# A change to a kernel

A Trainium2 kernel in raw Bass. Each change is traced through the code before it is run; then its result is given, and at the end why.

## The inputs

From the reference program:

~~~python
D_MODEL = 1024
BATCH = 1
SEQ = 512
DEPTH = 2
DEC_BATCH = 8
DEC_SEQ = 1
PAST_LEN = 4096
PAGE_SIZE = 128
N_MIXERS = 2
N_A_LAYERS = (DEPTH + 1) // 2
N_B_LAYERS = DEPTH // 2
D_CONV = D_MODEL
CONV_A_W = 3
D_RNN = D_MODEL
N_RG_BLOCKS = 8
RG_BLOCK = D_RNN // N_RG_BLOCKS
CONV_B_W = 4
RG_C = 8.0
N_GROUPS = 4
EXP_PER_GROUP = 8
N_EXPERTS = N_GROUPS * EXP_PER_GROUP
TOP_K = 2
D_EXPERT = 512
MOE_BLOCK = 128
ALPHA = (2.0 * DEPTH) ** 0.25
BETA = (8.0 * DEPTH) ** -0.25
LN_EPS = 1e-5
kernel_name = "hybrid_shortconv_rglru_hmoe_step"
~~~

## The kernel

This version passes the check below. Parts that the changes do not touch are left out, as marked.

~~~python
from contextlib import ExitStack
import concourse.bass as bass
from concourse import mybir
F32 = mybir.dt.float32
BF16 = mybir.dt.bfloat16
I32 = mybir.dt.int32
ALU = mybir.AluOpType
ACT = mybir.ActivationFunctionType
AX = mybir.AxisListType.X
P = 128
D = 1024
KT = D // P
SEQ = 512
DEC = 8
T = SEQ + DEC
TT = 104
NT = T // TT
LAST = SEQ - (NT - 1) * TT
HALF = T // 2
DEPTH = 2
# ... lines 21 to 25 left out
GROUPS = 4
EPG = 8
NE = GROUPS * EPG
TOPK = 2
FE = 512
FT = FE // P
FH = FE // 2
ROWS = 64
CAP = 48
OVER = T * TOPK // CAP
NBLK = NE + OVER
MAXQ = -(-T // CAP) - 1
RING = 9
# ... lines 39 to 44 stand in the diff
R_SB = R_WA + WA
R_H = R_SB + DEC * (WB - 1)
R_WB = R_H + DEC
R_BB = R_WB + WB
# ... lines 49 to 55 stand in the diff
POS_OUT = (POS_IN[0] + U_IN[0], POS_IN[1] + U_IN[1])
POS_EXP = (POS_OUT[0] + U_OUT, POS_OUT[1] + U_OUT)
UNROLL = 3
# ... lines 59 to 62 left out
PAIR = (0, 1, 2, 3, 0, 1, 2, 0)
NC = GROUPS + NE
TRIPS = (NE - HEAD - 1) // UNROLL
TAIL = range(HEAD + TRIPS * UNROLL, NE)
def ring_slot(pos):
    return pos % RING
# ... lines 69 to 78 left out
def build(nc, a, outs):
    y_prompt, y_sample, na_p, na_s, nb_p, nb_s, nh_p, nh_s = outs
    with ExitStack() as ctx:
        def sb(name, shape, dt=F32):
            return ctx.enter_context(nc.sbuf_tensor(name, shape, dt))
        def sem(name):
            return ctx.enter_context(nc.semaphore(name))
# ... lines 86 to 99 stand in the diff
        new_cols = sb("new_cols", [P, KT, 20])
        before = sb("before", [TT, TT], BF16)
        ones = sb("ones", [TT, TT], BF16)
# ... lines 103 to 116 stand in the diff
        xT = A[:, :].rearrange("p (k t) -> p k t", k=KT)
        hT = Bt[:, :].rearrange("p (k t) -> p k t", k=KT)
        xtok = C[:TT, 0:NT * D].rearrange("p (i d) -> p i d", i=NT)
# ... lines 120 to 133 stand in the diff
            for s in shape[1:]:
# ... lines 135 to 149 left out
        oh = route([TT, TOPK, NT, NE])
        s5 = route([TT, 16, NT])
        ohtok = route([TT, TOPK, NT, NE])
# ... lines 153 to 158 left out
        rowhot = route([TT, TOPK * NT, CAP])
        rowover = route([TT, TOPK * NT, CAP])
# ... lines 161 to 170 stand in the diff
        hidT = C[:, 5 * D + FH:5 * D + FH + FT * ROWS]
        yo = [A[:, 3 * D + KT * ROWS:4 * D], Bt[:, 7 * 512:8 * 512], C[:, 5 * D + 512:6 * D]]
# ... lines 173 to 180 stand in the diff
        act_c = sem("act_c")
# ... lines 182 to 184 left out
        loaded = sems("loaded", RING)
        first_in = sems("first_in", 2)
        freed = sem("freed")
        L = range(DEPTH)
# ... lines 189 to 206 left out
        gb_in = sem("gb_in")
# ... lines 208 to 212 left out
        xn_done = sem("xn_done")
        x1_out = sem("x1_out")
        mean_ok = sem("mean_ok")
        sq2_ok = sem("sq2_ok")
# ... lines 217 to 220 left out
        final_out = sem("final_out")
        g_mul = [sem(f"g_mul{l}") for l in L]
        v_mul = [sem(f"v_mul{l}") for l in L]
# ... lines 224 to 229 stand in the diff
        gex_ok = sem("gex_ok")
# ... lines 231 to 234 left out
        hot_ok = sem("hot_ok")
        idx_mm = sem("idx_mm")
        idx_ok = [sem(f"idx_ok{l}") for l in L]
# ... lines 238 to 245 left out
        y_act = [sem(f"y_act{l}") for l in L]
        h_mm = [sem(f"h_mm{l}") for l in L]
        h_sb = [sem(f"h_sb{l}") for l in L]
        y_out = sems("y_out", UNROLL)
        v_cur = [sem(f"v_cur{l}") for l in L]
# ... lines 251 to 257 left out
        v_y = [sem(f"v_y{l}") for l in L]
        v_ya = [sem(f"v_ya{l}") for l in L]
# ... lines 260 to 269 stand in the diff
        gates = [a["moe_w_gate"][l].rearrange("e (p k) f -> e p (k f)", k=KT) for l in L]
        ups = [a["moe_w_up"][l].rearrange("e (p k) f -> e p (k f)", k=KT) for l in L]
# ... lines 272 to 277 stand in the diff
        block = ctx.enter_context(nc.Block())
        @block.sync
        def _(sp):
            def room(pos, off=0):
                if pos >= RING:
                    sp.wait_ge(freed, pos - RING + 1 + off)
            def expert(l, pos, e, off=0):
                for u, w in enumerate((gates, ups, downs)):
# ... lines 286 to 288 left out
                    sp.dma_start(out, w[l][e]).then_inc(loaded[s], 16)
            def input_unit0(c):
# ... lines 291 to 296 stand in the diff
            def input_unit1(m):
                pos = POS_IN[1] + m
                room(pos)
                for j in range(2):
                    out = ring[:, ring_slot(pos), :].rearrange("p (k j q) -> p k j q", k=KT, j=2)
                    sp.dma_start(out[:, :, j, :], w_in1[:, :, j, m, :]).then_inc(loaded[ring_slot(pos)], 16)
            def prompt_in(i):
                sp.dma_start(xtok[:, i, :], a["x_prompt"][0, i * TT:(i + 1) * TT, :]).then_inc(x_in[i], 16)
            prompt_in(0)
            prompt_in(1)
            sp.dma_start(xtok[:LAST, NT - 1, :], a["x_prompt"][0, SEQ - LAST:, :]).then_inc(x_in[NT - 1], 16)
# ... lines 308 to 310 left out
            for l in L:
                if l == 0:
                    for c in range(1, KT):
# ... lines 314 to 325 stand in the diff
                    out = ring[:, ring_slot(pos), :].rearrange("p (k n) -> p k n", k=KT // 2)
                    sp.dma_start(out, w_out[l][:, u * KT // 2:(u + 1) * KT // 2, :]).then_inc(loaded[ring_slot(pos)], 16)
# ... lines 328 to 333 stand in the diff
                    for j in range(UNROLL):
                        expert(l, POS_EXP[l] + 3 * (HEAD + j), i * UNROLL + (HEAD + j), i * (3 * UNROLL))
                for e in TAIL:
                    expert(l, POS_EXP[l] + 3 * e, e)
                sp.wait_ge(idx_ok[l], 2)
                n_over = sp.value_load(over_i[0:1, OVER:OVER + 1], min_val=0, max_val=OVER)
                with sp.If(n_over > 0):
                    sp.wait_ge(y_mm[l], NE)
                    with sp.Fori(0, n_over) as o:
                        sp.wait_ge(v_y[l], o + 1)
                        e = sp.value_load(over_i[0:1, bass.ds(o, 1)], min_val=0, max_val=NE - 1)
                        for u, w in enumerate((gates, ups, downs)):
                            out = ring[:, u, :] if u < 2 else ring[:, u, :].rearrange("p (m n) -> p m n", m=FT)
# ... lines 347 to 352 stand in the diff
            def step(ins):
                n[0] += 1
# ... lines 355 to 361 stand in the diff
            pool.affine_select(out=before[:, :], in_=before[:, :], compare_op=ALU.is_gt, fill=0.0,
                               base=0, pattern=[[1, TT]], channel_multiplier=-1).then_inc(consts, 1)
            pool.memset(ones[:, :], 1.0).then_inc(consts, 1)
            pool.memset(half_neg[:, :], -0.5).then_inc(consts, 1)
            pool.memset(ones_f[:, :], 1.0).then_inc(consts, 1)
            pool.memset(wr[:, :, NC:], 1.0).then_inc(consts, 1)
            pool.iota(iota[:, :], pattern=[[1, max(CAP, NBLK)]], base=0, channel_multiplier=0,
                      allow_small_or_imprecise_dtypes=True).then_inc(consts, 1)
            pool.iota(thr[:, :], pattern=[[CAP, MAXQ]], base=CAP, channel_multiplier=0,
# ... lines 371 to 386 stand in the diff
                        out=xg[e % UNROLL][:CAP], out_offset=None, in_=x1_dram[l],
# ... lines 388 to 426 stand in the diff
                for k in range(KT):
                    mm = pe.matmul(bank, lhs(k), rhs(k), start=(k == 0), stop=(k == KT - 1))
# ... lines 429 to 431 left out
            def first_turn(i):
                pe.wait_ge(x_in[i], 16 if i < NT - 1 else 32)
                if i == NT - 1:
                    pe.wait_ge(setup_dve, 1)
# ... lines 436 to 442 stand in the diff
                return mm
# ... lines 444 to 446 left out
            def conv_product(c, j, n, hf, first=False):
                s = ring_slot(c)
# ... lines 449 to 455 stand in the diff
            pe.wait_ge(setup_dve, NT)
# ... lines 457 to 459 left out
            conv_product(0, 1, 0, 1).then_inc(mm_in[0], 1)
# ... lines 461 to 469 stand in the diff
            conv_product(0, 0, 2, 0)
# ... lines 471 to 481 left out
            def input_product(c, jj, hf):
# ... lines 483 to 485 left out
                col = (1 - jj) * 2 * P + (c % 2) * P
# ... lines 487 to 491 left out
            def out_part(l, m, lo, hi, free=False):
# ... lines 493 to 500 stand in the diff
                return mm
            for l in L:
# ... lines 503 to 592 left out
                for j in range(NT):
# ... lines 594 to 611 stand in the diff
                        mm = pe.transpose(ps[:, 0, k * ROWS:(k + 1) * ROWS], xv[:, k, :], ident[:ROWS, :ROWS])
                        if free and k == 0:
                            mm.then_inc(freed, 1)
                    mm.then_inc(done, 1)
                def project(u, slot, free, prior=True):
                    for k in range(KT):
                        for hf in range(2):
                            col = k * FE + hf * FH
# ... lines 620 to 703 left out
        def _(act):
            n = [0]
            def step(ins):
                n[0] += 1
                ins.then_inc(act_c, 1)
                act.wait_ge(act_c, n[0])
            def rows_in(r, k, src):
                act.dma_start(rowt[r:r + k, :], src).then_inc(row_in, 16)
# ... lines 712 to 716 left out
            rows_in(R_SB, DEC * 3, a["state_conv_b"][0].rearrange("b w d -> (b w) d"))
            rows_in(R_H, DEC, a["state_h"][0])
# ... lines 719 to 736 stand in the diff
                return v.rearrange("p (a b) -> p a b", a=2)
            def banks(pair):
                return ps[:, 2 * pair:2 * pair + 2, :HALF]
            for c in range(KT):
                act.wait_ge(mm_in[0], 3 * c + 1)
# ... lines 742 to 752 stand in the diff
# ... lines 753 to 755 left out
                        act.activation(halves(tmp[2]), banks(2), ACT.Sigmoid,
                                       bias=feat[:, c, R_GA:R_GA + 1]).then_inc(sig_ok, 1)
                        act.wait_ge(mm_gate, 2 * c + 2)
                        act.activation(halves(tmp[3]), banks(3), ACT.Sigmoid,
                                       bias=feat[:, c, R_GX:R_GX + 1]).then_inc(sig_ok, 1)
# ... lines 761 to 807 left out
# ... lines 808 to 815 stand in the diff
                act.wait_ge(gsh_ok, l + 1)
                act.activation(gex, gsh, ACT.Exp).then_inc(gex_ok, 1)
# ... lines 818 to 827 stand in the diff
                    act.activation(gated, ps[:, 1, :FH], ACT.Silu).then_inc(silu_ok[l], 1)
                    act.wait_ge(y_mm[l], e + 1)
                    j = e0 % UNROLL
# ... lines 831 to 845 stand in the diff
                with act.Fori(0, TRIPS) as i:
                    for j in range(UNROLL):
# ... lines 848 to 850 left out
                act.wait_ge(idx_ok[l], 2)
                n_over = act.value_load(over_i[0:1, OVER:OVER + 1], min_val=0, max_val=OVER)
                with act.If(n_over > 0):
                    all_rows_out(act, l)
                    with act.Fori(0, n_over) as o:
                        act.wait_ge(v_gu[l], o + 1)
# ... lines 857 to 869 stand in the diff
                    act.activation(xk[i], xk[i], ACT.Identity, bias=stat[:, 4, i:i + 1],
                                   scale=stat[:, 3, i:i + 1]).then_inc(xn_done, 1)
                def into_xT(i):
                    act.wait_ge(turned2, i + 1)
# ... lines 874 to 897 stand in the diff
        def _(dve):
            n = [0]
            def step(ins):
                n[0] += 1
                ins.then_inc(dve_c, 1)
                dve.wait_ge(dve_c, n[0])
            def tsc(out, x, s1, op, s2=None, op1=None):
                return dve.tensor_scalar(out, x, s1, s2, op, op1) if op1 else dve.tensor_scalar(out, x, s1, None, op)
            tt, stt = dve.tensor_tensor, dve.scalar_tensor_tensor
            for n_, i in enumerate(FIRST_ORDER):
                dve.wait_ge(setup_mm, n_ + 1)
# ... lines 909 to 915 stand in the diff
            step(tsc(spx[:, 3, :], lam, -1.0, ALU.mult))
# ... lines 917 to 952 left out
            for c in range(KT):
# ... lines 954 to 961 left out
# ... lines 962 to 969 stand in the diff
            for l in L:
                if l == 1:
                    R, I, DEC_A, TH, G1 = tmp[2], tmp[3], tmp[4], tmp[5], tmp[8]
                    dve.wait_ge(xn_done, 2 * NT)
# ... lines 974 to 1014 left out
                def add_square(m):
# ... lines 1016 to 1019 left out
                    else:
                        dve.memset(stat[:, 7, :], 0.0).then_inc(zsum_ok, 1)
                for m in range(KT):
                    dve.wait_ge(out_mm, KT * l + m + 1)
# ... lines 1024 to 1038 stand in the diff
                    return ps[:TT, 6, 200 + c * NC:200 + (c + 1) * NC].unsqueeze(1).broadcast_to([TT, NT, NC])
# ... lines 1040 to 1043 left out
                tsc(stat[:, 2, :], stat[:, 2, :], 0.0, ALU.max, LN_EPS, ALU.add).then_inc(var_ok, 1)
# ... lines 1045 to 1052 left out
                def v10(k):
                    return s10[:, k, :]
                def over(v, n_):
                    return v.unsqueeze(2).broadcast_to([TT, NT, n_])
# ... lines 1057 to 1088 left out
                tt(rowhot, over10(v10(1), CAP), iota[:, :CAP].unsqueeze(1).broadcast_to([TT, TOPK * NT, CAP]),
                   ALU.is_equal).then_inc(hot_ok, 1)
                step(dve.tensor_copy(cnt, ps[:TT, 7, NT * NE:(NT + 1) * NE]))
# ... lines 1092 to 1099 stand in the diff
                dve.wait_ge(e_ok, l + 1)
# ... lines 1101 to 1111 left out
                def overflow():
# ... lines 1113 to 1115 left out
                    step(stt(v10(7), v10(2), float(NE - 1), v10(3), ALU.add, ALU.add))
# ... lines 1117 to 1136 stand in the diff
                def turned_rows(done, half, ready, v):
                    dve.wait_ge(done, v)
                    tt(xgT, ps[:, 0, :KT * ROWS].rearrange("p (k t) -> p k t", k=KT),
                       gb[:, 2 * l, :].unsqueeze(2).broadcast_to([P, KT, ROWS]), ALU.mult).then_inc(half, 1)
                    dve.wait_ge(half, v)
                    tt(xgT, xgT, gb[:, 2 * l + 1, :].unsqueeze(2).broadcast_to([P, KT, ROWS]), ALU.add).then_inc(ready, 1)
# ... lines 1143 to 1177 left out
                with dve.If(n_over > 0):
                    dve.wait_ge(y_mm[l], NE)
                    with dve.Fori(0, n_over) as o:
# ... lines 1181 to 1185 left out
                        dve.wait_ge(v_out[l], o * 32 + 32)
                    dve.memset(stat[:, 7, :], 0.0).then_inc(over_done[l], 1)
# ... lines 1188 to 1198 stand in the diff
                    dve.wait_ge(sq2_ok, NT * l + i + 1)
                    tsc(st(2, i), st(6, i), LN_EPS, ALU.add).then_inc(var_ok, 1)
                def scaling(i):
                    dve.wait_ge(rstd_ok, n2 + i + 1)
                    tt(st(4, i), st(1, i), st(3, i), ALU.mult).then_inc(norm_ok, 1)
                def into_xT(i):
# ... lines 1205 to 1218 stand in the diff
                    if 1 <= i <= NT:
                        variance(i - 1)
# ... lines 1221 to 1232 stand in the diff
    import numpy as np
# ... lines 1234 to 1241 left out
    outs = [nc.dram_tensor(f"out_{i}", list(s), F32, kind="ExternalOutput").ap() for i, s in enumerate(_OUTS)]
# ... lines 1243 to 1245 left out
~~~

## The check

Each version is built for the chip and then run in the instruction-level simulator with its race detector on. The run must end, and the outputs must be finite and agree with the reference within bounds. A version can fail by a data race, a semaphore race, a deadlock, NaN or inf, wrong values, a read of memory that it has not written, or a refusal by the build. The simulator fills memory that was never written with NaN and refuses most reads of bytes that still belong to an earlier tile.

## Change 1, to the kernel above

~~~diff
--- before.py
+++ after.py
@@ -39,6 +39,7 @@
 SLOT = KT * FE
 BIG = 1.0e30
 NOROW = 4096
+NODEST = 8192
 WA, WB = 3, 4
 R_SA = 0
 R_WA = R_SA + DEC * (WA - 1)
@@ -49,7 +50,11 @@
 R_GA = R_BB + 1
 R_GX = R_GA + 1
 R_LAM = R_GX + 1
-NROW = R_LAM + 1
+R_G1 = R_LAM + 1
+R_B1 = R_G1 + DEPTH
+R_G2 = R_B1 + DEPTH
+R_B2 = R_G2 + 1
+NROW = R_B2 + 1
 U_IN = (KT, KT // 2 + 1)
 U_OUT = 2
 POS_IN = (0, U_IN[0] + U_OUT + 3 * NE)
@@ -86,14 +91,15 @@
         def sems(name, n):
             return [sem(f"{name}{i}") for i in range(n)]
         x1_dram = [nc.dram_tensor(f"x1_{l}", [T, D], F32).ap() for l in range(DEPTH)]
-        rows_dram = nc.dram_tensor("yrows", [NBLK * CAP, D], F32).ap()
+        rows_dram = nc.dram_tensor("yrows", [T, TOPK, D], F32).ap()
+        half_rows = rows_dram.rearrange("t k (h n) -> (t k h) n", h=2)
         ring = sb("ring", [P, RING, SLOT])
         A = sb("A", [P, KT * T])
         Bt = sb("Bt", [P, KT * T])
         C = sb("C", [P, 6 * D])
         feat = sb("feat", [P, KT, NROW])
         wr = sb("wr", [P, KT, NC + 1])
-        gb = sb("gb", [P, 6, KT])
+        gb = sb("gb", [P, 2 * DEPTH, KT])
         ident = sb("ident", [P, P])
         conv0 = sb("conv0", [P, DEPTH, KT, DEC])
         spx = sb("spx", [P, 6, KT])
@@ -103,14 +109,14 @@
         iota = sb("iota", [TT, max(CAP, NBLK)])
         thr = sb("thr", [TT, MAXQ])
         tokid = sb("tokid", [TT, NT])
+        destid = sb("destid", [TT, TOPK, NT])
         rev = sb("rev", [TT, NE])
         ones_f = sb("ones_f", [TT, NE])
         unused = sb("unused", [TT, DEPTH])
         half_neg = sb("half_neg", [TT, NT])
         wts = sb("wts", [TT, TOPK * NT])
-        slot_i = sb("slot_i", [TT, TOPK * NT], I32)
         idx = sb("idx", [CAP, NBLK], I32)
-        cur = sb("cur", [CAP, 1], I32)
+        cur = sb("cur", [CAP, 3], I32)
         over_i = sb("over_i", [1, OVER + 1], I32)
         stat = sb("stat", [TT, 8, NT])
         ps = ctx.enter_context(nc.psum_tensor("ps", [P, 8, 512], F32))
@@ -120,14 +126,14 @@
         rowt = Bt[:NROW, 0:D]
         tmp = [C[:, i * T:(i + 1) * T] for i in range(9)]
         pad = C[:, 9 * T:10 * T + WB - 1]
-        zero = Bt[:, 3 * D:4 * D]
         xk = [C[:TT, i * D:(i + 1) * D] for i in range(NT)]
         sq, sq_sum = C[:, T:2 * T], C[:, 0:T]
         wb = C[:, 2 * T:2 * T + KT * NC].rearrange("p (k c) -> p k c", k=KT)
         new_rows = C[:20, 5 * D:6 * D]
         gain, shift = Bt[:TT, 0:D], Bt[:TT, D:2 * D]
-        picks = [[[v[:TT, (2 * i + k) * D:(2 * i + k + 1) * D] for k in range(TOPK)] for i in range(2)]
-                 for v in (Bt, A)]
+        spare = [ring[:TT, ring_slot(POS_EXP[1] + u), v * 2 * D:(v + 1) * 2 * D] for u in range(2) for v in range(2)]
+        picks = [[v.rearrange("t (k d) -> t k d", k=TOPK) for v in (*spare, last)]
+                 for last in (Bt[:TT, 0:2 * D], A[:TT, 0:2 * D])]
         rt = [0]
         def route(shape):
             n = 1
@@ -161,10 +167,13 @@
         blkhot = route([TT, TOPK * NT, OVER])
         big8 = route([TT, NE, MAXQ])
         prod = route([TT, TOPK, NT * NE])
+        ohdest = ohtok
+        blkdest = big8.rearrange("p a b -> p (a b)")[:, :TOPK * NT * OVER].rearrange("p (c o) -> p c o", o=OVER)
         lgm = rowover.rearrange("p a b -> p (a b)")[:, :NT * NC].rearrange("p (i c) -> p i c", i=NT)
         ovcmp = Bt[0:1, 0:OVER * NE].rearrange("p (a b) -> p a b", a=OVER)
         picked = sb("picked", [TT, NT, NE], BF16)
-        assert rt[0] <= 7 * 512, rt[0]
+        dest = Bt[:CAP, rt[0]:rt[0] + 2 * NBLK].bitcast(I32).rearrange("p (h b) -> p h b", h=2)
+        assert rt[0] + 2 * NBLK <= 7 * 512, rt[0]
         xg = [A[:ROWS, i * D:(i + 1) * D] for i in range(UNROLL)]
         xgT = A[:, 3 * D:3 * D + KT * ROWS].rearrange("p (k t) -> p k t", k=KT)
         gated = C[:, 5 * D:5 * D + FH]
@@ -173,8 +182,6 @@
         x_in = sems("x_in", NT)
         row_in = sem("row_in")
         wr_in = sem("wr_in")
-        zero_ok = sem("zero_ok")
-        zero_out = sem("zero_out")
         pool_c = sem("pool_c")
         consts = sem("consts")
         dve_c = sem("dve_c")
@@ -224,6 +231,7 @@
         var_ok = sem("var_ok")
         rstd_ok = sem("rstd_ok")
         x_done = sem("x_done")
+        x_done2 = sem("x_done2")
         scaled = sem("scaled")
         logit_mm = sem("logit_mm")
         gsh_ok = sem("gsh_ok")
@@ -260,10 +268,10 @@
         v_hmm = [sem(f"v_hmm{l}") for l in L]
         v_hsb = [sem(f"v_hsb{l}") for l in L]
         v_out = [sem(f"v_out{l}") for l in L]
-        pick_in = [sem(f"pick_in{l}_{j}") for l in L for j in range(2)]
+        rows_in_sb = sems("rows_in_sb", NT)
         state_out = sem("state_out")
-        w_in0 = a["a_w_in"][0].rearrange("(p k) (j m q) -> p k j m q", k=KT, j=3, m=KT)
-        w_in1 = a["b_w_in"][0].rearrange("(p k) (j m q) -> p k j m q", k=KT, j=2, m=KT // 2)
+        w_in0 = a["a_w_in"][0].rearrange("(k p) (j m q) -> p k j m q", k=KT, j=3, m=KT)
+        w_in1 = a["b_w_in"][0].rearrange("(k p) (j m q) -> p k j m q", k=KT, j=2, m=KT // 2)
         w_out = [w[0].rearrange("(k p) n -> p k n", p=P) for w in (a["a_w_out"], a["b_w_out"])]
         w_ga = a["b_gate_a_w"][0].rearrange("n p j -> p n j")
         w_gx = a["b_gate_x_w"][0].rearrange("n p j -> p n j")
@@ -272,6 +280,9 @@
         downs = [a["moe_w_down"][l].rearrange("e (m p) n -> e p m n", p=P) for l in L]
         def prompt_rows(i):
             return TT if i < NT - 1 else LAST
+        def router_weights(engine, l):
+            for name, lo, hi in (("moe_w_group", 0, GROUPS), ("moe_w_expert", GROUPS, NC)):
+                engine.dma_start(wr[:, :, lo:hi], a[name][l].rearrange("(k p) g -> p k g", k=KT)).then_inc(wr_in, 16)
         def all_rows_out(engine, l):
             for j in range(UNROLL):
                 engine.wait_ge(y_out[j], rows_target(l + 1, j, 0))
@@ -291,6 +302,11 @@
                 for j in range(3):
                     out = ring[:, ring_slot(c), :KT * 3 * P].rearrange("p (k j q) -> p k j q", k=KT, j=3)
                     sp.dma_start(out[:, :, j, :], w_in0[:, :, j, c, :]).then_inc(loaded[ring_slot(c)], 16)
+            def rows_back(l):
+                all_rows_out(sp, l)
+                sp.wait_ge(scaled, l + 1)
+                for i in range(NT):
+                    sp.dma_start(picks[l][i], rows_dram[i * TT:(i + 1) * TT]).then_inc(rows_in_sb[i], 16)
             def first_unit(j):
                 out = ring[:, 0, :KT * 3 * P].rearrange("p (k j q) -> p k j q", k=KT, j=3)
                 sp.dma_start(out[:, :, j, :], w_in0[:, :, j, 0, :]).then_inc(first_in[2 - j] if j else loaded[0], 16)
@@ -314,12 +330,15 @@
                         input_unit0(c)
                 else:
                     for m in range(KT // 2):
+                        if m == 2:
+                            rows_back(0)
                         input_unit1(m)
                     pos = POS_IN[1] + KT // 2
                     room(pos)
                     for j, w in enumerate((w_ga, w_gx)):
                         out = ring[:, ring_slot(pos), j * D:(j + 1) * D].rearrange("p (n q) -> p n q", n=KT)
                         sp.dma_start(out, w).then_inc(loaded[ring_slot(pos)], 16)
+                    router_weights(sp, 1)
                 for u in range(U_OUT):
                     pos = POS_OUT[l] + u
                     room(pos)
@@ -328,6 +347,8 @@
                 if l == 0:
                     sp.dma_start(na_s[0, :, 0, :], a["state_conv_a"][0, :, 1, :]).then_inc(state_out, 16)
                     sp.dma_start(nb_s[0, :, 0:2, :], a["state_conv_b"][0, :, 1:3, :]).then_inc(state_out, 16)
+                if l == 1:
+                    sp.wait_ge(sq2_ok, NT)
                 for e in range(HEAD):
                     expert(l, POS_EXP[l] + 3 * e, e)
                 with sp.Fori(0, TRIPS) as i:
@@ -347,6 +368,7 @@
                             sp.dma_start(out, w[l][e]).then_inc(v_load[l], 16)
                     sp.wait_ge(over_done[l], 1)
                 sp.nop()
+            rows_back(1)
         @block.gpsimd
         def _(pool):
             n = [0]
@@ -355,7 +377,6 @@
                 ins.then_inc(pool_c, 1)
                 pool.wait_ge(pool_c, n[0])
             step(pool.memset(ident[:, :], 0.0))
-            pool.memset(zero, 0.0).then_inc(zero_ok, 1)
             step(pool.memset(before[:, :], 1.0))
             pool.affine_select(out=ident[:, :], in_=ident[:, :], compare_op=ALU.not_equal, fill=1.0,
                                base=0, pattern=[[-1, P]], channel_multiplier=1).then_inc(consts, 1)
@@ -371,16 +392,18 @@
                       allow_small_or_imprecise_dtypes=True).then_inc(consts, 1)
             pool.iota(tokid[:, :], pattern=[[TT, NT]], base=-NOROW, channel_multiplier=1,
                       allow_small_or_imprecise_dtypes=True).then_inc(consts, 1)
+            pool.iota(destid[:, :, :], pattern=[[2, TOPK], [4 * TT, NT]], base=-NODEST, channel_multiplier=4,
+                      allow_small_or_imprecise_dtypes=True).then_inc(consts, 1)
             pool.iota(rev[:, :], pattern=[[-1, NE]], base=NE, channel_multiplier=0,
                       allow_small_or_imprecise_dtypes=True).then_inc(consts, 1)
-            pool.wait_ge(consts, 10)
+            pool.wait_ge(consts, 11)
             for l in L:
                 pool.wait_ge(var_ok, l + 1 + l * NT)
                 pool.tensor_tensor(stat[:, 3, :], stat[:, 2, :], half_neg[:, :], ALU.pow).then_inc(rstd_ok, 1)
                 pool.wait_ge(x1_out, 16 * NT * (l + 1))
                 pool.wait_ge(turned1, NT * (l + 1))
                 pool.wait_ge(idx_ok[l], 1)
-                for e in range(NE):
+                def gather(e):
                     if e >= UNROLL:
                         pool.wait_ge(t_mm[l], e - UNROLL + 1)
                     pool.indirect_dma_start(
@@ -388,39 +411,52 @@
                         in_offset=bass.IndirectOffsetOnAxis(ap=idx[:, e:e + 1], axis=0),
                         bounds_check=T - 1, oob_is_err=False,
                     ).then_inc(gath[UNROLL * l + e % UNROLL], 16)
-                pool.wait_ge(idx_ok[l], 2)
+                def scatter(rows, where, done):
+                    for nh in range(2):
+                        pool.indirect_dma_start(
+                            out=half_rows, out_offset=bass.IndirectOffsetOnAxis(ap=where(nh), axis=0),
+                            in_=rows[nh * ROWS:nh * ROWS + CAP, :], in_offset=None,
+                            bounds_check=2 * TOPK * T - 1, oob_is_err=False,
+                        ).then_inc(done, 16)
+                for e in range(NE + UNROLL + 1):
+                    if e < NE:
+                        gather(e)
+                    if e == UNROLL + 1:
+                        pool.wait_ge(idx_ok[l], 2)
+                    if e > UNROLL:
+                        d = e - UNROLL - 1
+                        pool.wait_ge(y_act[l], d + 1)
+                        scatter(yo[d % UNROLL], lambda nh: dest[:, nh, d:d + 1], y_out[d % UNROLL])
                 n_over = pool.value_load(over_i[0:1, OVER:OVER + 1], min_val=0, max_val=OVER)
                 with pool.If(n_over > 0):
                     pool.wait_ge(t_mm[l], NE)
+                    def settle():
+                        pool.tensor_tensor(unused[:, l:l + 1], half_neg[:, :1], half_neg[:, :1],
+                                           ALU.mult).then_inc(v_cur[l], 1)
                     with pool.Fori(0, n_over) as o:
                         pool.tensor_copy(cur[:, 0:1], idx[:, bass.ds(o + NE, 1)]).then_inc(v_cur[l], 1)
-                        pool.wait_ge(v_cur[l], o * 2 + 1)
-                        pool.tensor_tensor(unused[:, l:l + 1], half_neg[:, :1], half_neg[:, :1],
-                                           ALU.mult).then_inc(v_cur[l], 1)
+                        pool.tensor_copy(cur[:, 1:2], dest[:, 0, bass.ds(o + NE, 1)]).then_inc(v_cur[l], 1)
+                        pool.tensor_copy(cur[:, 2:3], dest[:, 1, bass.ds(o + NE, 1)]).then_inc(v_cur[l], 1)
+                        pool.wait_ge(v_cur[l], o * 5 + 3)
+                        settle()
                         pool.indirect_dma_start(
                             out=xg[0][:CAP], out_offset=None, in_=x1_dram[l],
                             in_offset=bass.IndirectOffsetOnAxis(ap=cur[:, 0:1], axis=0),
                             bounds_check=T - 1, oob_is_err=False,
                         ).then_inc(v_gath[l], 16)
-                        pool.wait_ge(v_y[l], o + 2)
+                        pool.wait_ge(v_ya[l], o + 1)
+                        settle()
+                        scatter(yo[0], lambda nh: cur[:, 1 + nh:2 + nh], v_out[l])
+                        pool.wait_ge(v_out[l], o * 32 + 32)
                     pool.wait_ge(over_done[l], 1)
                 pool.nop()
-                all_rows_out(pool, l)
-                pool.wait_ge(scaled, l + 1)
-                for i in range(NT + 1):
-                    if i < NT:
-                        if i >= 2:
-                            pool.wait_ge(sq2_ok, NT * l + i - 1)
-                        for k in range(TOPK):
-                            c = k * NT + i
-                            pool.indirect_dma_start(
-                                out=picks[l][i % 2][k], out_offset=None, in_=rows_dram,
-                                in_offset=bass.IndirectOffsetOnAxis(ap=slot_i[:, c:c + 1], axis=0),
-                            ).then_inc(pick_in[2 * l + i % 2], 16)
-                    if i >= 1:
-                        pool.wait_ge(var_ok, (l + 1) + l * NT + i)
-                        pool.tensor_tensor(stat[:, 3, i - 1:i], stat[:, 2, i - 1:i], half_neg[:, :1],
-                                           ALU.pow).then_inc(rstd_ok, 1)
+                for i in range(NT):
+                    pool.wait_ge(var_ok, (l + 1) + l * NT + i + 1)
+                    pool.tensor_tensor(stat[:, 3, i:i + 1], stat[:, 2, i:i + 1], half_neg[:, :1],
+                                       ALU.pow).then_inc(rstd_ok, 1)
+                    if l == 1 and i < NT - 1:
+                        pool.wait_ge(x_done, i + 1)
+                        pool.tensor_tensor(xk[i], xk[i], shift, ALU.add).then_inc(x_done2, 1)
         @block.tensor
         def _(pe):
             def product(bank, lhs, rhs, first=False):
@@ -436,7 +472,7 @@
                     pe.wait_ge(setup_act, 1)
                 turn_tile(xtok[:, i, :], FIRST_BANK[i], 0, i).then_inc(setup_mm, 1)
             def turn_tile(x, bank0, q, i):
-                xv = x.rearrange("r (p k) -> r k p", k=KT)
+                xv = x.rearrange("r (k p) -> r k p", k=KT)
                 for k in range(KT):
                     mm = pe.transpose(ps[:, bank0 + k // 4, (k % 4) * TT:(k % 4 + 1) * TT], xv[:, k, :],
                                       ident[:TT, :TT])
@@ -449,7 +485,7 @@
                 return product(ps[:, 2 * (n % 4) + hf, :HALF],
                                lambda k: ring[:, s, (k * 3 + j) * P:(k * 3 + j + 1) * P],
                                lambda k: xT[:, k, hf * HALF:(hf + 1) * HALF], first=first)
-            pe.wait_ge(consts, 10)
+            pe.wait_ge(consts, 11)
             warm(WARM)
             for i in FIRST_ORDER:
                 first_turn(i)
@@ -461,9 +497,9 @@
             pe.wait_ge(first_in[0], 16)
             conv_product(0, 2, 1, 0)
             conv_product(0, 2, 1, 1).then_inc(mm_in[0], 1)
-            pe.wait_ge(row_in, 16 * 9)
+            pe.wait_ge(row_in, 16 * 13)
             for r in range(KT):
-                mm = pe.transpose(ps[:, 7, r * NROW:(r + 1) * NROW], rowt[:, r * P:(r + 1) * P],
+                mm = pe.transpose(ps[:, 6 + r // 4, (r % 4) * NROW:(r % 4 + 1) * NROW], rowt[:, r * P:(r + 1) * P],
                                   ident[:NROW, :NROW])
             mm.then_inc(setup_mm, 1)
             pe.wait_ge(loaded[0], load_target(0))
@@ -493,8 +529,8 @@
                 for hf in range(2):
                     for k in range(lo, hi):
                         s = ring_slot(POS_OUT[l] + k // (KT // 2))
-                        col = (k % (KT // 2)) * D + m
-                        mm = pe.matmul(ps[:, 2 * PAIR[m] + hf, :HALF], ring[:, s, col:col + D - KT + 1:KT],
+                        col = (k % (KT // 2)) * D + m * P
+                        mm = pe.matmul(ps[:, 2 * PAIR[m] + hf, :HALF], ring[:, s, col:col + P],
                                        hT[:, k, hf * HALF:(hf + 1) * HALF], start=(k == 0), stop=(k == KT - 1))
                         if free and hf == 0 and k == lo:
                             mm.then_inc(freed, 1)
@@ -594,18 +630,23 @@
                     mm = pe.matmul(ps[:TT, 7, NT * NE:(NT + 1) * NE], ones[:, :], picked[:, j, :],
                                    start=(j == 0), stop=(j == NT - 1))
                 mm.then_inc(rank_mm, 1)
-                pe.wait_ge(hot_ok, 2 * l + 1)
+                pe.wait_ge(hot_ok, 3 * l + 1)
                 pe.wait_ge(xn_done, 2 * NT * l + NT)
                 for c in range(TOPK * NT):
                     mm = pe.matmul(ps[:CAP, 5, :NE], rowhot[:, c, :], ohtok[:, c // NT, c % NT, :],
                                    start=(c == 0), stop=(c == TOPK * NT - 1))
                 mm.then_inc(idx_mm, 1)
                 def overflow_rows():
-                    pe.wait_ge(hot_ok, 2 * l + 2)
-                    for c in range(TOPK * NT):
-                        mm = pe.matmul(ps[:CAP, 5, :OVER], rowover[:, c, :], blkhot[:, c, :],
-                                       start=(c == 0), stop=(c == TOPK * NT - 1))
-                    mm.then_inc(idx_mm, 1)
+                    def sums(at, n_, lhs, rhs):
+                        for c in range(TOPK * NT):
+                            mm = pe.matmul(ps[:CAP, 5, at:at + n_], lhs[:, c, :], rhs(c),
+                                           start=(c == 0), stop=(c == TOPK * NT - 1))
+                        return mm
+                    pe.wait_ge(hot_ok, 3 * l + 2)
+                    sums(64, NE, rowhot, lambda c: ohdest[:, c // NT, c % NT, :]).then_inc(idx_mm, 1)
+                    pe.wait_ge(hot_ok, 3 * l + 3)
+                    sums(128, OVER, rowover, lambda c: blkhot[:, c, :])
+                    sums(192, OVER, rowover, lambda c: blkdest[:, c, :]).then_inc(idx_mm, 1)
                 def turn_rows(x, done, free=False):
                     xv = x.rearrange("r (p k) -> r k p", k=KT)
                     for k in range(KT):
@@ -719,18 +760,19 @@
             rows_in(R_WB, WB, a["b_conv_w"][0])
             for r, name in ((R_BB, "b_conv_b"), (R_GA, "b_gate_a_b"), (R_GX, "b_gate_x_b"), (R_LAM, "b_lambda")):
                 rows_in(r, 1, a[name])
-            for j, (name, l) in enumerate((("ln1_g", 0), ("ln1_b", 0), ("ln1_g", 1), ("ln1_b", 1), ("ln2_g", 0), ("ln2_b", 0))):
-                act.dma_start(gb[:, j, :], a[name][l].rearrange("(p k) -> p k", k=KT)).then_inc(gb_in, 16)
-            def router_weights(l):
-                for name, lo, hi in (("moe_w_group", 0, GROUPS), ("moe_w_expert", GROUPS, GROUPS + NE)):
-                    act.dma_start(wr[:, :, lo:hi],
-                                  a[name][l].rearrange("(p k) g -> p k g", k=KT)).then_inc(wr_in, 16)
+            rows_in(R_G1, DEPTH, a["ln1_g"])
+            rows_in(R_B1, DEPTH, a["ln1_b"])
+            rows_in(R_G2, 1, a["ln2_g"][0:1])
+            rows_in(R_B2, 1, a["ln2_b"][0:1])
+            for l in L:
+                for j, name in enumerate(("ln1_g", "ln1_b")):
+                    act.dma_start(gb[:, 2 * l + j, :], a[name][l].rearrange("(p k) -> p k", k=KT)).then_inc(gb_in, 16)
             for n_, i in enumerate(FIRST_ORDER):
                 act.wait_ge(setup_mm, n_ + 1)
                 act.activation(xT[:, 4:8, i * TT:(i + 1) * TT],
                                ps[:, FIRST_BANK[i] + 1, :4 * TT].rearrange("p (k t) -> p k t", k=4),
                                ACT.Copy).then_inc(setup_act, 1)
-            router_weights(0)
+            router_weights(act, 0)
             act.wait_ge(lam_ok, 1)
             act.activation(spx[:, 2, :], spx[:, 1, :], ACT.Exp, scale=-1.0).then_inc(lam_ok, 1)
             def halves(v):
@@ -742,11 +784,6 @@
                 if c >= 2:
                     act.wait_ge(ev_b[0], c - 1)
                 act.activation(halves(tmp[c % 2]), banks((3 * c) % 4), ACT.Copy).then_inc(ev_a[0], 1)
-                if c == 1:
-                    act.wait_ge(zero_ok, 1)
-                    for i in range(NE * CAP, NBLK * CAP, P):
-                        n = min(P, NBLK * CAP - i)
-                        act.dma_start(rows_dram[i:i + n, :], zero[:n]).then_inc(zero_out, 16)
             for l in L:
                 if l == 1:
                     def recurrence_gates(c):
@@ -808,8 +845,7 @@
                 act.wait_ge(norm_ok, l + 1 + l * NT)
                 for i in range(NT):
                     act.wait_ge(turned1, NT * l + i + 1)
-                    act.activation(xk[i].rearrange("r (p k) -> r k p", k=KT),
-                                   ps[:TT, 2 * (i % 3):2 * (i % 3) + 2, :].rearrange("r a (k p) -> r (a k) p", k=4),
+                    act.activation(xk[i].rearrange("r (a b) -> r a b", a=2), ps[:TT, 2 * (i % 3):2 * (i % 3) + 2, :],
                                    ACT.Identity, bias=stat[:, 4, i:i + 1], scale=stat[:, 3, i:i + 1]).then_inc(xn_done, 1)
                     act.wait_ge(xn_done, 2 * NT * l + i + 1)
                     act.dma_start(x1_dram[l][i * TT:(i + 1) * TT, :], xk[i]).then_inc(x1_out, 16)
@@ -818,10 +854,6 @@
                 act.wait_ge(d_ok, l + 1)
                 act.activation(s5[:, 8, :], s5[:, 7, :], ACT.Exp).then_inc(e_ok, 1)
                 act.wait_ge(state_out, 16 * (4, 8)[l])
-                def rows_to_dram(row, rows, done):
-                    for nh in range(2):
-                        act.dma_start(rows_dram[bass.ds(row, CAP), nh * 512:(nh + 1) * 512],
-                                      rows[nh * ROWS:nh * ROWS + CAP, :]).then_inc(done, 16)
                 def expert(e, e0, trip=0):
                     act.wait_ge(gu_mm[l], e + 1)
                     act.wait_ge(hid_ok[l], e)
@@ -831,15 +863,11 @@
                     if e0 >= UNROLL:
                         act.wait_ge(y_out[j], rows_target(l, j, e0 // UNROLL) + trip * 32)
                     act.activation(yo[j], ps[:, 2, :], ACT.Copy).then_inc(y_act[l], 1)
-                    act.wait_ge(y_act[l], e + 1)
-                    rows_to_dram(e * CAP, yo[j], y_out[j])
                 for e in range(HEAD):
                     expert(e, e)
                     if e == 0:
                         act.wait_ge(idx_ok[l], 2)
                         norm_loads(2 * l)
-                        if l == 0:
-                            router_weights(1)
                     if e == 2 and l == 1:
                         act.wait_ge(scaled, l + 1)
                         norm_loads(2 * l + 1)
@@ -857,13 +885,11 @@
                         act.activation(gated, ps[:, 1, :FH], ACT.Silu).then_inc(v_silu[l], 1)
                         act.wait_ge(v_y[l], o + 2)
                         act.activation(yo[0], ps[:, 2, :], ACT.Copy).then_inc(v_ya[l], 1)
-                        act.wait_ge(v_ya[l], o + 1)
-                        rows_to_dram(o * CAP + NE * CAP, yo[0], v_out[l])
                         act.wait_ge(v_out[l], o * 32 + 32)
                 act.nop()
                 def spread(i):
                     act.wait_ge(mean_ok, NT * l + i + 1)
-                    act.activation(picks[l][i % 2][0], xk[i], ACT.Square, bias=stat[:, 5, i:i + 1], scale=1.0 / 32,
+                    act.activation(picks[l][i][:, 0, :], xk[i], ACT.Square, bias=stat[:, 5, i:i + 1], scale=1.0 / 32,
                                    accum_out=stat[:, 6, i:i + 1]).then_inc(sq2_ok, 1)
                 def normal(i):
                     act.wait_ge(norm_ok, l + 1 + l * NT + i + 1)
@@ -874,24 +900,24 @@
                     for k in range(4, KT):
                         mm = act.activation(xT[:, k, i * TT:(i + 1) * TT],
                                             ps[:, 5 + 2 * (i % 2), (k - 4) * TT:(k - 3) * TT], ACT.Identity,
-                                            bias=gb[:, 5, k:k + 1], scale=gb[:, 4, k:k + 1])
+                                            bias=feat[:, k, R_B2:R_B2 + 1], scale=feat[:, k, R_G2:R_G2 + 1])
                     mm.then_inc(xT_act, 1)
+                def result(i):
+                    rows = prompt_rows(i)
+                    act.wait_ge(x_done2, i + 1)
+                    act.dma_start(y_prompt[0, i * TT:i * TT + rows, :], xk[i][:rows]).then_inc(final_out, 16)
+                    if rows < TT:
+                        act.dma_start(y_sample[:, 0, :], xk[i][rows:]).then_inc(final_out, 16)
                 spread(0)
                 for i in range(NT):
                     if i + 1 < NT:
                         spread(i + 1)
-                    if l == 0:
-                        normal(i)
-                        if i >= 1:
-                            into_xT(i - 1)
-                    else:
-                        rows = prompt_rows(i)
-                        act.wait_ge(x_done, i + 1)
-                        act.dma_start(y_prompt[0, i * TT:i * TT + rows, :], xk[i][:rows]).then_inc(final_out, 16)
-                        if rows < TT:
-                            act.dma_start(y_sample[:, 0, :], xk[i][rows:]).then_inc(final_out, 16)
-                if l == 0:
-                    into_xT(NT - 1)
+                    normal(i)
+                    if l == 0 and i >= 1:
+                        into_xT(i - 1)
+                    if l == 1 and i >= 1:
+                        result(i - 1)
+                into_xT(NT - 1) if l == 0 else result(NT - 1)
             act.wait_ge(final_out, 16 * (NT + 1))
             act.wait_ge(state_out, 16 * 8)
         @block.vector
@@ -909,7 +935,7 @@
                 dve.tensor_copy(xT[:, 0:4, i * TT:(i + 1) * TT],
                                 ps[:, FIRST_BANK[i], :4 * TT].rearrange("p (k t) -> p k t", k=4)).then_inc(setup_dve, 1)
             dve.wait_ge(setup_mm, NT + 1)
-            dve.tensor_copy(feat[:, :, :], ps[:, 7, :KT * NROW].rearrange("p (c r) -> p c r", c=KT)
+            dve.tensor_copy(feat[:, :, :].rearrange("p (a c) r -> p a (c r)", a=2), ps[:, 6:8, :4 * NROW]
                             ).then_inc(setup_dve, 1)
             dve.wait_ge(setup_dve, NT + 1)
             lam = feat[:, :, R_LAM]
@@ -962,8 +988,6 @@
                 step(stt(tmp[2][:, :SEQ], pad[:, 1:SEQ + 1], tap(R_WA + 1, c), tmp[2][:, :SEQ], ALU.mult, ALU.add))
                 step(stt(tmp[3], u, tap(R_WA + 2, c), tmp[2], ALU.mult, ALU.add))
                 dve.wait_ge(mm_in[0], 3 * c + 3)
-                if c * T + T > 3 * D:
-                    dve.wait_ge(zero_out, 16 * -(-OVER * CAP // P))
                 tt(halves(hT[:, c, :]), banks((3 * c + 2) % 4), halves(tmp[3]), ALU.mult).then_inc(h_done[0], 1)
             def st(r, i):
                 return stat[:, r, i:i + 1]
@@ -1024,15 +1048,15 @@
                     stt(halves(xT[:, m, :]), halves(xT[:, m, :]), ALPHA, banks(PAIR[m]), ALU.mult, ALU.add).then_inc(zT_done, 1)
                     if m == 0:
                         dve.wait_ge(wr_in, 32 * (l + 1))
-                        dve.wait_ge(gb_in, 16 * 6)
-                        tt(wb, wr[:, :, :NC], gb[:, 2 * l + 1, :].unsqueeze(2).broadcast_to([P, KT, NC]), ALU.mult)
-                        tt(wr[:, :, :NC], wr[:, :, :NC], gb[:, 2 * l, :].unsqueeze(2).broadcast_to([P, KT, NC]),
+                        dve.wait_ge(gb_in, 16 * 2 * DEPTH)
+                        tt(wb, wr[:, :, :NC], feat[:, :, R_B1 + l].unsqueeze(2).broadcast_to([P, KT, NC]), ALU.mult)
+                        tt(wr[:, :, :NC], wr[:, :, :NC], feat[:, :, R_G1 + l].unsqueeze(2).broadcast_to([P, KT, NC]),
                            ALU.mult).then_inc(wg_ok, 1)
                     else:
                         add_square(m - 1)
                 add_square(KT - 1)
                 dve.wait_ge(logit_mm, l + 1)
-                dve.wait_ge(consts, 10)
+                dve.wait_ge(consts, 11)
                 def by_token(v):
                     return v.unsqueeze(2).broadcast_to([TT, NT, NC])
                 def by_logit(c):
@@ -1092,8 +1116,11 @@
                 step(tt(big8, cnt.unsqueeze(2).broadcast_to([TT, NE, MAXQ]),
                         thr[:, :].unsqueeze(1).broadcast_to([TT, NE, MAXQ]), ALU.is_gt))
                 step(dve.tensor_reduce(nbl, big8, AX, ALU.add))
-                dve.wait_ge(idx_mm, 2 * l + 1)
+                dve.wait_ge(idx_mm, 3 * l + 1)
                 tsc(idx[:, :NE], ps[:CAP, 5, :NE], float(NOROW), ALU.add).then_inc(idx_ok[l], 1)
+                for k in range(TOPK):
+                    ins = tt(ohdest[:, k], oh[:, k], over(destid[:, k, :], NE), ALU.mult)
+                ins.then_inc(hot_ok, 1)
                 dve.wait_ge(gex_ok, l + 1)
                 step(dve.tensor_reduce(v5(2), gex, AX, ALU.add))
                 step(dve.reciprocal(v5(3), v5(2)))
@@ -1117,20 +1144,23 @@
                     step(tt(v10(7), v10(7), v10(5), ALU.subtract))
                     step(tt(v10(7), v10(7), v10(6), ALU.mult))
                     step(tt(v10(7), v10(7), v10(5), ALU.add))
-                    step(stt(slot_i[:, :], v10(7), float(CAP), v10(4), ALU.mult, ALU.add))
                     step(tt(rowover, over10(v10(4), CAP), iota[:, :CAP].unsqueeze(1).broadcast_to([TT, TOPK * NT, CAP]),
                             ALU.is_equal))
                     step(tt(blkhot, over10(v10(7), OVER),
                             iota[:, NE:NBLK].unsqueeze(1).broadcast_to([TT, TOPK * NT, OVER]), ALU.is_equal))
                     for k in range(TOPK):
-                        b = blkhot[:, k * NT:(k + 1) * NT, :]
-                        ins = tt(b, b, over(tokid[:, :], OVER), ALU.mult)
+                        b = slice(k * NT, (k + 1) * NT)
+                        tt(blkdest[:, b, :], blkhot[:, b, :], over(destid[:, k, :], OVER), ALU.mult)
+                        ins = tt(blkhot[:, b, :], blkhot[:, b, :], over(tokid[:, :], OVER), ALU.mult)
                     ins.then_inc(hot_ok, 1)
                     step(tt(ovcmp, cum[0:1, :].unsqueeze(1).broadcast_to([1, OVER, NE]),
                             iota[0:1, :OVER].unsqueeze(2).broadcast_to([1, OVER, NE]), ALU.is_le))
                     step(dve.tensor_reduce(s10[0:1, 8:12, :].rearrange("p a b -> p (a b)")[:, :OVER], ovcmp, AX, ALU.add))
-                    dve.wait_ge(idx_mm, 2 * l + 2)
-                    tsc(idx[:, NE:], ps[:CAP, 5, :OVER], float(NOROW), ALU.add)
+                    dve.wait_ge(idx_mm, 3 * l + 3)
+                    tsc(idx[:, NE:], ps[:CAP, 5, 128:128 + OVER], float(NOROW), ALU.add)
+                    for nh in range(2):
+                        tsc(dest[:, nh, :NE], ps[:CAP, 5, 64:64 + NE], float(NODEST + nh), ALU.add)
+                        tsc(dest[:, nh, NE:], ps[:CAP, 5, 192:192 + OVER], float(NODEST + nh), ALU.add)
                     dve.tensor_copy(over_i[:, OVER:], cum[0:1, NE - 1:])
                     tsc(over_i[:, :OVER], s10[0:1, 8:12, :].rearrange("p a b -> p (a b)")[:, :OVER], float(NE - 1),
                         ALU.min).then_inc(idx_ok[l], 1)
@@ -1188,11 +1218,11 @@
                 dve.nop()
                 n2 = l + 1 + l * NT
                 def first_choice(i):
-                    dve.wait_ge(pick_in[2 * l + i % 2], 32 * (i // 2 + 1))
-                    step(stt(xk[i], picks[l][i % 2][0], wts[:, i:i + 1], xk[i], ALU.mult, ALU.add))
+                    dve.wait_ge(rows_in_sb[i], 16 * (l + 1))
+                    step(stt(xk[i], picks[l][i][:, 0, :], wts[:, i:i + 1], xk[i], ALU.mult, ALU.add))
                 def second_choice(i):
                     z = xk[i]
-                    step(stt(z, picks[l][i % 2][1], wts[:, NT + i:NT + i + 1], z, ALU.mult, ALU.add, accum_out=st(0, i)))
+                    step(stt(z, picks[l][i][:, 1, :], wts[:, NT + i:NT + i + 1], z, ALU.mult, ALU.add, accum_out=st(0, i)))
                     tsc(st(1, i), st(0, i), -1.0 / D, ALU.mult)
                     tsc(st(5, i), st(0, i), -1.0 / (32 * D), ALU.mult).then_inc(mean_ok, 1)
                 def variance(i):
@@ -1205,14 +1235,17 @@
                     dve.wait_ge(turned2, i + 1)
                     for k in range(4):
                         mm = tsc(xT[:, k, i * TT:(i + 1) * TT], ps[:, 4 + 2 * (i % 2), k * TT:(k + 1) * TT],
-                                 gb[:, 4, k:k + 1], ALU.mult, gb[:, 5, k:k + 1], ALU.add)
+                                 feat[:, k, R_G2:R_G2 + 1], ALU.mult, feat[:, k, R_B2:R_B2 + 1], ALU.add)
                     mm.then_inc(xT_dve, 1)
                 def affine(i):
                     if i == 0:
                         dve.wait_ge(par_in, 32 * 3)
-                    step(stt(xk[i], xk[i], st(1, i), gain, ALU.add, ALU.mult))
-                    dve.wait_ge(rstd_ok, n2 + i + 1)
-                    stt(xk[i], xk[i], st(3, i), shift, ALU.mult, ALU.add).then_inc(x_done, 1)
+                    dve.wait_ge(xn_done, 3 * NT + i + 1)
+                    tt(xk[i], xk[i], gain, ALU.mult).then_inc(x_done, 1)
+                    if i == NT - 1:
+                        dve.wait_ge(x_done, NT)
+                        dve.wait_ge(x_done2, NT - 1)
+                        tt(xk[i], xk[i], shift, ALU.add).then_inc(x_done2, 1)
                 for i in range(NT + 2):
                     if i < NT:
                         first_choice(i)
@@ -1221,12 +1254,9 @@
                     if i < NT:
                         second_choice(i)
                     if 1 <= i <= NT:
-                        if l == 0:
-                            scaling(i - 1)
-                        else:
-                            affine(i - 1)
-                    if l == 0 and i >= 2:
-                        into_xT(i - 2)
+                        scaling(i - 1)
+                    if i >= 2:
+                        into_xT(i - 2) if l == 0 else affine(i - 2)
 _OUTS = [(1, SEQ, D), (DEC, 1, D), (1, 1, WA - 1, D), (1, DEC, WA - 1, D), (1, 1, WB - 1, D),
          (1, DEC, WB - 1, D), (1, 1, D), (1, DEC, D)]
 def kernel(**inputs):
~~~

### Trace

1. Hunks in order.
   - NODEST is added, and NROW grows by ln rows from 59 to 65.
   - rows_dram becomes [T, 2, D] with a half-row view. gb shrinks to 4 columns.
   - `destid` and a 3-wide `cur` are new. `zero`, `slot_i` and the zero semaphores go.
   - `picks` moves to ring slots plus Bt or A. `ohdest`, `blkdest` and `dest` are placed in Bt.
   - `x_done2` and `rows_in_sb` are new.
   - w_in0, w_in1, the router weights, turn_tile and the w_out columns change to (k p) order.
   - SP gains `rows_back`, the layer 1 router weights and a wait on sq2_ok.
   - Pool scatters expert rows, and in layer 1 adds `shift`.
   - PE spreads the feature transposes over banks 6 and 7, and adds destination sums in bank 5.
   - ACT stops storing rows and runs `normal` in both layers.
   - DVE splits the layer 1 affine and runs `scaling` in both layers.

2. Rows and counts. R_G1=59, R_B1=61, R_G2=63, R_B2=64, NROW=65. Eight blocks would need 520 columns, over the 512 of one bank; four per bank take 260. The DVE copy of `ps[:, 6:8, :4 * NROW]` matches. Four new `rows_in` calls take row_in from 9 to 13, gb_in is 4 transfers against `16 * 2 * DEPTH`, and consts rises by one iota to 11. Bank 6 is read earlier by DVE, and `pe.wait_ge(setup_dve, NT)` precedes the transposes. The wait before the next product in bank 6 is left out.

3. Does the feature order stay consistent? turn_tile puts feature k*128+p in xT[:, k]; w_in0 and w_in1 rows follow. w_out columns `m * P` give block m, matching the residual `xT[:, m, :]`. Router rows and `feat[:, :, R_G1 + l]` are (k p) too. xk is now copied contiguously from two banks. Expert inputs keep (p k) in turn_rows, gates and gb. Consistent.

4. Destinations. destid = 4p + 2k + 416i - 8192, which is 4·token + 2k - 8192. Adding 8192+nh gives the index in "(t k h)". Token 519, k=1, nh=1 gives 2079, equal to the bound. An empty slot gives 8192 or 8193 and is skipped. Every (token, choice) has one slot, so all 2080 half rows should be written.

5. Bank 5 groups: columns 0:32, 64:96, 128:149, 192:213. Could `start` of a later group spoil an earlier one? The Trainium skill's PSUM page says it clears bits and not data, and each group ends before the next begins. DVE reads 0:32 before it increments hot_ok to 3l+2, on which PE waits. hot_ok and idx_mm each rise three times per layer, matching the waits.

6. Does `dest` survive? The printed route sizes alone are 320+80+320+480+480+210+320+320=2530, so it starts beyond `gain, shift` (0:2048). The assert keeps it under 3584, where yo[1] begins. The full total cannot be formed because some sizes are left out.

7. Pool main loop. e=4: gather(4) needs t_mm 2, then idx_ok 2, then y_act 1, then scatter(0). ACT's fourth expert waits for scatter(0), which depends on nothing later. At e=35 scatter(31) waits for y_act 32. No cycle shows. The overflow trip increments v_cur 5 times (3 copies, 2 settles) and waits for 5o+3, so trip 0 waits for 3 and trip 1 for 8. It then waits for v_out 32(o+1) before `cur` is rewritten.

8. Ring picks. POS_EXP[1]=113, giving slots 5 and 6. At rows_back(0), the last users are positions 104 and 105, finished once all_rows_out passes. Units 106 to 112 use slots 7, 8, 0, 1, 2, 3, 4. Position 113 is loaded only after `sp.wait_ge(sq2_ok, NT)`, by which time every layer 0 pick has been read. For l=1 the fifth pick is A 0:2048, where the gathered rows are already consumed.

9. Removed waits: zero_out guarded hT against the zero source, which is gone. pick_in is replaced by rows_in_sb[i], one DMA per layer, target 16(l+1).

10. The tail of layer 1, by hand. n2 = 2+5 = 7. The first `pow` of layer 1 brings rstd_ok to 7. Pool:
   - i=0: waits var_ok 8, `pow` makes rstd_ok 8, then `pool.wait_ge(x_done, i + 1)`, that is x_done 1.
   - i=1: would wait var_ok 9 and make rstd_ok 9.

   DVE:
   - Trip 0: first_choice(0), second_choice(0).
   - Trip 1: variance(0) makes var_ok 8; scaling(0) waits rstd_ok 8, met.
   - Trip 2: first_choice(2), variance(1) makes var_ok 9, second_choice(2), then scaling(1) waits `rstd_ok, n2 + i + 1` = 9, and only after that affine(0).

11. Can anything else supply either count? x_done is incremented only by `tt(xk[i], xk[i], gain, ALU.mult)` in affine; the first is affine(0), behind scaling(1) in DVE's stream. rstd_ok 9 comes only from Pool's `pow` of i=1, behind the wait for x_done 1 in Pool's stream. A wait in a stream holds all that follows it. Pool waits for DVE's affine(0), while DVE waits in scaling(1) for Pool: a closed cycle, on every schedule. ACT's normal(0) can finish, but that satisfies neither wait.

12. Layer 0 escapes it, since the x_done wait is under `l == 1` and into_xT(i-2) needs nothing of Pool. So the run should reach the end of layer 1 first.

13. The x_done2 counts themselves would be ordered: Pool makes four, DVE waits for `NT - 1` before the fifth. No semaphore race shows there.

14. Weighing: layout, indices, bank groups and buffer reuse close on printed lines. The left-out bank 6 wait and route total are possible faults only. The cycle of step 10 is certain and independent of data. The forecast is a hang in the final normalisation of layer 1, with Pool at x_done 1 and DVE at rstd_ok 9.

Verdict before the run: it deadlocks (chance of passing: 3 in 100).

### Result

The version deadlocked.

~~~text
DeadlockException: Deadlock detected!
simulate(): machine quiescent with 15 timeline(s) still parked — deadlock:
  Core 0: DVE waits for PL, PL waits for DVE.
  The program has branches, so an instruction said to be still to come may never run.
  Core 0: DVE is stuck at I-5925 (TensorTensor, kernel.py:1233): rstd_ok (Sem168) is 8 and must be >= 9. PL 
~~~

## Trying a fix

Steps 10 and 11 found this fault: DVE stuck at a TensorTensor on rstd_ok 8 against 9 is `scaling(1)`. The Pool part is cut off; its wait fits x_done 1. The shift of tile i-1 must follow `pow` i, as `affine(i-1)` follows `scaling(i)`.

~~~diff
--- before.py
+++ after.py
@@ -455,7 +455,7 @@
                     pool.tensor_tensor(stat[:, 3, i:i + 1], stat[:, 2, i:i + 1], half_neg[:, :1],
                                        ALU.pow).then_inc(rstd_ok, 1)
-                    if l == 1 and i < NT - 1:
-                        pool.wait_ge(x_done, i + 1)
-                        pool.tensor_tensor(xk[i], xk[i], shift, ALU.add).then_inc(x_done2, 1)
+                    if l == 1 and i >= 1:
+                        pool.wait_ge(x_done, i)
+                        pool.tensor_tensor(xk[i - 1], xk[i - 1], shift, ALU.add).then_inc(x_done2, 1)
         @block.tensor
         def _(pe):
~~~

Pool now makes rstd_ok 9 before it waits for x_done 1, so `scaling(1)` and then `affine(0)` can run. The shifts still cover tiles 0 to 3, so x_done2 reaches `NT - 1` before DVE adds the fifth. ACT's `result(i - 1)` waits only for work already reachable. The remaining risk is a wrong value or a race in the new layout that the deadlock hid; the counts close, so a pass is likely. Chance of passing: 83 in 100.

The patched version passed the check.

The run confirms that the cycle is gone: the patched version ends within bounds; it was not run on a chip. The patch cures the fault and keeps the change's split of the affine between the engines. Pool adds `shift` to tile i-1 only after the `pow` of tile i; DVE's order, with `affine(i-1)` behind `scaling(i)`, never allowed it earlier. The printed result does not say whether the overflow branch was taken.

## Why change 1 failed

The rule comes from the code: a wait holds everything behind it in its stream, so an awaited increment must not need work that stands behind the wait. Before the change, Pool did not wait for `x_done` in this loop. A chip would hang too (not run); the Trainium skill's page on debugging hangs lists unsatisfiable semaphore waits as a cause.

The trace in hindsight. The forecast was right. Steps 10 and 11 decided it and hold, with a single source for each awaited count. Recounted and correct: NROW 65, `POS_EXP[1]` 113, slots 5 and 6, bound 2079, route sum 2530, `v_cur` waits 3 and 8. Step 2 left the bank 6 wait open and step 6 the route total, because those lines are not printed. The failing version was built, so the assert of step 6 already held there. The patched version, which leaves those lines as they were, passed, and that settles the bank 6 wait for the simulator. Step 12 words one point too broadly: `into_xT(i - 2)` does stand behind Pool's `pow` of tile i-2, which `scaling(i - 2)` awaited a trip earlier in DVE's stream. It needs no Pool work that stands behind a wait for DVE's later stage, so the conclusion of step 12 stands. No second fault showed once the cycle was gone.

To carry over. When a change adds a wait to one engine's stream, or moves the work that a wait needs, write out the streams involved and check that the awaited increment needs, directly or through other engines, nothing still behind that wait.
